# A change to a kernel

A Trainium2 kernel in raw Bass. Each change is traced through the code before it is run; then its result is given, and at the end why.

## The inputs

From the reference program:

~~~python
D_MODEL = 1024
BATCH = 1
SEQ = 256
DEPTH = 2
DEC_BATCH = 8
DEC_SEQ = 1
PAST_LEN = 2048
PAGE_SIZE = 128
MIX_WIDTH = D_MODEL
HG_WIDTH = MIX_WIDTH // 2
HG_HEADS = 4
HG_DK = HG_WIDTH // HG_HEADS
HG_DV = HG_WIDTH // HG_HEADS
HG_CHUNK = 64
LRU_WIDTH = MIX_WIDTH - HG_WIDTH
LRU_BLOCKS = 8
LRU_BW = LRU_WIDTH // LRU_BLOCKS
LRU_C = 8.0
CONV_K = 4
IN_WIDTH = 4 * HG_WIDTH + 2 * LRU_WIDTH
D_FF = 2816
N_EXPERTS = 8
TOP_K = 2
D_FF_EXPERT = 3584
N_DENSE = (DEPTH + 1) // 2
N_MOE = DEPTH // 2
EPS = 1e-6
kernel_name = 'hymba_style_hgrn2_rglru_decoder_step'
_drawn_inputs = setup_inputs
def setup_inputs(seed: int = 0) -> dict:
    key = jax.random.key(seed)
    ks = jax.random.split(key, 32)
    f32 = jnp.float32
    def nrm(k, shape, scale):
        return jax.random.normal(k, shape, f32) * scale
    u = jax.random.uniform(ks[15], (DEPTH, LRU_WIDTH), f32, 0.9, 0.999)
    a0 = u ** (1.0 / LRU_C)
    return {
        'x_prompt': nrm(ks[0], (BATCH, SEQ, D_MODEL), 1.0),
        'x_sample': nrm(ks[1], (DEC_BATCH, DEC_SEQ, D_MODEL), 1.0),
        'state_hgrn': nrm(ks[2], (DEPTH, DEC_BATCH, HG_HEADS, HG_DK, HG_DV), 0.3),
        'state_lru': nrm(ks[3], (DEPTH, DEC_BATCH, LRU_WIDTH), 0.5),
        'state_conv': nrm(ks[4], (DEPTH, DEC_BATCH, CONV_K - 1, LRU_WIDTH), 1.0),
        'norm1_g': 1.0 + nrm(ks[5], (DEPTH, D_MODEL), 0.02),
        'w_in': nrm(ks[6], (DEPTH, D_MODEL, IN_WIDTH), D_MODEL ** -0.5),
        'lower_bounds': nrm(ks[7], (DEPTH, HG_WIDTH), 1.0),
        'hg_norm_g': 1.0 + nrm(ks[8], (DEPTH, HG_WIDTH), 0.02),
        'conv_w': nrm(ks[9], (DEPTH, CONV_K, LRU_WIDTH), CONV_K ** -0.5),
        'conv_b': nrm(ks[10], (DEPTH, LRU_WIDTH), 0.01),
        'w_ra': nrm(ks[11], (DEPTH, LRU_BLOCKS, LRU_BW, LRU_BW), LRU_BW ** -0.5),
        'b_ra': nrm(ks[12], (DEPTH, LRU_WIDTH), 0.01),
        'w_ix': nrm(ks[13], (DEPTH, LRU_BLOCKS, LRU_BW, LRU_BW), LRU_BW ** -0.5),
        'b_ix': nrm(ks[14], (DEPTH, LRU_WIDTH), 0.01),
        'lru_lambda': jnp.log(a0) - jnp.log1p(-a0),
        'w_out': nrm(ks[16], (DEPTH, MIX_WIDTH, D_MODEL), MIX_WIDTH ** -0.5),
        'norm2_g': 1.0 + nrm(ks[17], (DEPTH, D_MODEL), 0.02),
        'ffn_w1': nrm(ks[18], (N_DENSE, D_MODEL, D_FF), D_MODEL ** -0.5),
        'ffn_w3': nrm(ks[19], (N_DENSE, D_MODEL, D_FF), D_MODEL ** -0.5),
        'ffn_w2': nrm(ks[20], (N_DENSE, D_FF, D_MODEL), D_FF ** -0.5),
        'router_w': nrm(ks[21], (N_MOE, D_MODEL, N_EXPERTS), D_MODEL ** -0.5),
        'moe_w1': nrm(ks[22], (N_MOE, N_EXPERTS, D_MODEL, D_FF_EXPERT), D_MODEL ** -0.5),
        'moe_w3': nrm(ks[23], (N_MOE, N_EXPERTS, D_MODEL, D_FF_EXPERT), D_MODEL ** -0.5),
        'moe_w2': nrm(ks[24], (N_MOE, N_EXPERTS, D_FF_EXPERT, D_MODEL), D_FF_EXPERT ** -0.5),
        'final_norm_g': 1.0 + nrm(ks[25], (D_MODEL,), 0.02),
    }
def setup_inputs(seed=0):
    import zlib
    import numpy as np
    out = dict(_drawn_inputs(seed))
    spreads = {}
    factors = {'hg_norm_g': 3.025, 'b_ra': 26.184, 'b_ix': 17.41, 'final_norm_g': 7.863}
    for name, (base, spread) in spreads.items():
        noise = np.random.default_rng([zlib.crc32(name.encode()), seed]).standard_normal(out[name].shape)
        drawn = base * np.exp(spread * noise) if base else spread * noise
        out[name] = __import__('jax').numpy.asarray(drawn.astype(out[name].dtype))
    for name, factor in factors.items():
        out[name] = (out[name] * factor).astype(out[name].dtype)
    return out
~~~

## The kernel

This version passes the check below. Parts that the changes do not touch are left out, as marked.

~~~python
import concourse.bass as bass
from concourse import mybir
from contextlib import ExitStack
F32 = mybir.dt.float32
F32R = mybir.dt.float32r
I32 = mybir.dt.int32
ALU = mybir.AluOpType
ACT = mybir.ActivationFunctionType
AX = mybir.AxisListType
D, P = 1024, 128
DC = D // P
DEPTH = 2
NPROMPT, NSAMPLE = 256, 8
T = NPROMPT + NSAMPLE
HEADS = 4
TAPS = 4
D_FF, D_FFE, EXPERTS = 2816, 3584, 8
EPS = 1e-6
MERGE_ORDER = [4, 5, 6, 7, 0, 1, 2, 3]
SLOTS = P
PRODUCTS = 17
START = 1
GATE_BANK = [2, 3, 5]
TURN_BANK = [2, 3, 5, 6]
STATES_FIRST = 2
NORM_BANK = [4, 4, 0, 4, 4]
TINY, LN_TINY = 1e-19, -43.74911676688687
TOKEN_TILES = [(0, 0, 128), (1, 128, 128), (2, 256, 8)]
RAW, SPLIT = 6, 3
EARLY = [1, 2]
LEVEL_LAG = SPLIT + 4
UNIT = 2048
IN_UNITS, OUT_UNITS = 12, 4
FF_STEPS = D_FF // 256
EX_STEPS = D_FFE // 512
IN_BASE = [0, IN_UNITS + OUT_UNITS + 3 * FF_STEPS]
OUT_BASE = [b + IN_UNITS for b in IN_BASE]
FF_BASE = OUT_BASE[0] + OUT_UNITS
EX_BASE = OUT_BASE[1] + OUT_UNITS
EX_UNITS = 6 * EX_STEPS
IN_COLS = [512, 0, 1024, 2048, 2560, 1536]
V_N1, V_N2, V_NF, V_LB, V_HG, V_CW, V_CB, V_RA, V_IX, V_LAM, V_ROWS = (
    0, 16, 32, 40, 48, 56, 88, 96, 104, 112, 120)
V_SLRU, V_SCONV, V_COLS = 128, 192, 384
O_LRUP, O_CONVP, O_LRUS, O_XRS, O_COLS = 0, 4, 16, 48, 80
def trunk(nc, x_prompt, x_sample, state_hgrn, state_lru, state_conv, norm1_g, w_in, lower_bounds,
# ... lines 47 to 51 left out
    with ctx:
        base0 = (nc.sbuf_base + 31) // 32 * 32
        slab_bytes = (nc.sbuf_usable_end - base0 - 64) // 32 * 32
        ctx.enter_context(nc.sbuf_tensor("slab", [P, slab_bytes // 4], F32))
        places = {}
        def at(name, offset, shape, dt=F32):
            size = 4
            for n in shape:
                size *= n
            assert offset % 32 == 0 and offset + size <= slab_bytes, (name, offset, size)
            places[name] = offset + (size + 31) // 32 * 32
            return nc.alloc_sbuf_tensor_at(name, [P] + list(shape), dt, offset=base0 + offset)
        def end(name):
            return places[name]
# ... lines 66 to 73 left out
        before = at("before", end("iota"), [P])
# ... lines 75 to 79 left out
        HH = end("small")
# ... lines 81 to 83 left out
        WORK = end("h_lo")
        zq = at("zq", WORK, [HEADS, T])
        zf = at("zf", end("zq"), [HEADS, T])
        zv = at("zv", end("zf"), [HEADS, T])
        zg = at("zg", end("zv"), [HEADS, T])
# ... lines 89 to 99 left out
        v_diag = [at("v_diag0", end("v_tok"), [2, HEADS, P], F32R),
                  at("v_diag1", end("key"), [2, HEADS, P], F32R)]
        xc = at("xc", end("k_tok"), [HEADS, T])
        heads = lev[0]
        m_hi = at("m_hi", places["lev0"], [DC, T], F32R)
        m_lo = at("m_lo", places["lev2"], [DC, T], F32R)
        s_fin = at("s_fin", end("xc"), [HEADS, P])
        outs = at("outs", end("s_fin"), [O_COLS])
        outs_t = at("outs_t", end("outs"), [P])
# ... lines 109 to 133 left out
        ps = ctx.enter_context(nc.psum_tensor("ps", [P, 8, 512], F32))
# ... lines 135 to 144 left out
        def sem(name):
            names[name] = ctx.enter_context(nc.semaphore(name))
            return names[name]
# ... lines 148 to 159 left out
        z_done, z_free = sem("z_done"), sem("z_free")
        f_sig, q_sig, g_sig, gelu_in, gelu_sig = (sem("f_sig"), sem("q_sig"), sem("g_sig"),
                                                  sem("gelu_in"), sem("gelu_sig"))
        f_ready, q_ready, cum_ready = sem("f_ready"), sem("q_ready"), sem("cum_ready")
        gelu_ready, vs_high, vs_split = sem("gelu_ready"), sem("vs_high"), sem("vs_split")
        qf_ready, qk_done, st_read = sem("qf_ready"), sem("qk_done"), sem("st_read")
        clamp_ready, ln_ready = sem("clamp_ready"), sem("ln_ready")
        lev_in, lev_exp, lev_ready = sem("lev_in"), sem("lev_exp"), sem("lev_ready")
        sc_done, sc_taken = sem("sc_done"), sem("sc_taken")
        v_turned, v_ready = sem("v_turned"), sem("v_ready")
        kd_in, kd_exp, kd_ready, kd_turned, kd_tok_ready = (
# ... lines 171 to 176 left out
        conv_ready, gates_done, gates_ready = (sem("conv_ready"), sem("gates_done"),
                                               sem("gates_ready"))
# ... lines 179 to 201 left out
        def unit_of(base, i=0):
            return base % RAW, base % SPLIT, 16 * (base // RAW + 1) + 16 * i, base + RAW * i
# ... lines 204 to 206 left out
            def load(base, src, i=0, first=False):
                slot, _, _, u = unit_of(base, i)
                if not first:
                    sp.wait_ge(split, u - RAW + 1)
                shape = list(src.shape)
                dst = raw[:, slot, :].rearrange("p (c n) -> p c n", c=shape[1])
                sp.dma_start(dst, src).then_inc(landed[slot], 16)
# ... lines 214 to 217 left out
            def columns(w, n0, n=256):
                return w.rearrange("(c p) n -> p c n", p=P)[:, :, n0:n0 + n]
            def load_in(l):
                for u in range(IN_UNITS):
                    load(IN_BASE[l] + u, columns(w_in[l], IN_COLS[u // 2] + 256 * (u % 2)),
                         first=IN_BASE[l] + u < RAW)
                for u in range(OUT_UNITS):
                    load(OUT_BASE[l] + u, columns(w_out[l], 256 * u))
# ... lines 226 to 245 left out
            def load_up(base, e, n0, i):
                for k, w in enumerate((ew1, ew3)):
                    for half in range(2):
                        load(base + 2 * k + half,
                             w[:, bass.ds(e * DC + 4 * half, 4), bass.ds(n0, 512)], i)
            def load_down(base, e, s, i):
                for half in range(2):
                    load(base + half,
                         ew2[:, bass.ds(e * (4 * EX_STEPS) + s * 4 + 2 * half, 2), :], i)
            def expert(b, e):
                it = (b * EXPERTS + e) * EX_STEPS
                load_up(EX_BASE, e, 0, it)
                with sp.Fori(1, EX_STEPS) as s:
                    load_up(EX_BASE + 4, e, s * 512, it + s - 1)
                    load_down(EX_BASE + 8, e, s - 1, it + s - 1)
                load_down(EX_BASE + 4 + 6 * (EX_STEPS - 1), e, EX_STEPS - 1, it)
# ... lines 262 to 270 left out
        def _(pool):
            steps = [0]
            def link(ins):
                steps[0] += 1
                ins.then_inc(pool_step, 1)
                pool.wait_ge(pool_step, steps[0])
# ... lines 277 to 280 left out
            pool.memset(eps, EPS).then_inc(pool_step, 1)
            steps[0] = 5
            pool.wait_ge(pool_step, 5)
            link(pool.affine_select(out=ident[:, :], in_=ident[:, :], compare_op=ALU.not_equal,
                                    fill=1.0, base=0, pattern=[[-1, P]], channel_multiplier=1))
            pool.affine_select(out=before[:, :], in_=ones[:, :], compare_op=ALU.is_gt, fill=0.0,
                               base=0, pattern=[[1, P]], channel_multiplier=-1
                               ).then_inc(pool_step, 1)
            pool.affine_select(out=valid, in_=valid, compare_op=ALU.is_gt, fill=0.0, base=T,
                               pattern=[[-P, 3]], channel_multiplier=-1).then_inc(pool_step, 1)
            pool.iota(iota[:, :], pattern=[[1, P]], base=0, channel_multiplier=0,
                      allow_small_or_imprecise_dtypes=True).then_inc(pool_step, 1)
            pool.iota(rank, pattern=[[-1, EXPERTS]], base=EXPERTS, channel_multiplier=0,
                      allow_small_or_imprecise_dtypes=True).then_inc(pool_step, 1)
            pool.iota(xor_st[:, 0, :], pattern=[[0, P]], base=0, channel_multiplier=1
                      ).then_inc(pool_step, 1)
            pool.iota(xor_st[:, 1, :], pattern=[[1, P]], base=0, channel_multiplier=0
                      ).then_inc(pool_step, 1)
            steps[0] += 6
            pool.wait_ge(pool_step, steps[0])
            pool.sem_inc(consts, 1)
            for l in range(DEPTH):
                for k, w in enumerate((w_ra, w_ix)):
                    for half in range(2):
                        rows = slice(64 * half, 64 * half + 64)
                        pool.dma_start(gate_w[rows, l, k, :, rows],
                                       w[l].rearrange("(j two) c d -> two c j d", two=2)[half]
                                       ).then_inc(gw_landed, 16)
            pool.dma_start(rw[:, :, :], router_w[0].rearrange("(c p) e -> p c e", p=P)
                           ).then_inc(rw_landed, 16)
            pool.dma_start(conv_sample[:, :, 0:2, :], state_conv[:, :, 1:3, :]
                           ).then_inc(rows_stored, 16)
            for l in range(DEPTH):
                pool.wait_ge(cum_ready, l + 1)
                for k in range(8):
                    half = 1 << k
                    if k >= 3:
                        pool.wait_ge(sc_done, PRODUCTS * l + (2 * (k - 3) + 4))
                    parts = lambda a: a[:, :, 0:NPROMPT].rearrange(
                        "p h (n two m) -> p h n two m", two=2, m=half)
                    cv, xv = parts(cum), parts(lev[k % 3])
                    mid = cv[:, :, :, 0, half - 1:half].broadcast_to(
                        [P, HEADS, NPROMPT // (2 * half), half])
                    pool.tensor_tensor(xv[:, :, :, 0, :], mid, cv[:, :, :, 0, :], ALU.subtract
                                       ).then_inc(lev_in, 1)
                    pool.tensor_tensor(xv[:, :, :, 1, :], cv[:, :, :, 1, :], mid, ALU.subtract
                                       ).then_inc(lev_in, 1)
                pool.wait_ge(sc_done, PRODUCTS * l + 14)
                pool.tensor_tensor(lev[2][:, :, 0:NPROMPT],
                                   cum[:, :, NPROMPT - 1:NPROMPT].broadcast_to(
                                       [P, HEADS, NPROMPT]), cum[:, :, 0:NPROMPT], ALU.subtract
                                   ).then_inc(kd_in, 1)
                pool.wait_ge(z_free, 4 + 24 * l + 20)
                link(pool.tensor_tensor(zf[:, :, :], zr[:, :, :], zr[:, :, :], ALU.mult))
                link(pool.tensor_scalar(zf[:, :, :], zf[:, :, :], 0.044715, 1.0, ALU.mult,
                                        ALU.add))
                pool.tensor_tensor(zf[:, :, :], zf[:, :, :], zr[:, :, :], ALU.mult
                                   ).then_inc(gelu_in, 1)
                pool.wait_ge(gelu_sig, l + 1)
                pool.tensor_tensor(zr[:, :, :], zr[:, :, :], zf[:, :, :], ALU.mult
                                   ).then_inc(gelu_ready, 1)
                pool.wait_ge(st_landed, 16 * (l + 1))
                for b in range(NSAMPLE):
                    pool.wait_ge(st_read, NSAMPLE * l + b + 1)
                    f_b = forget[:, :, NPROMPT + b:NPROMPT + b + 1].broadcast_to([P, HEADS, P])
                    st = hstate[:, HEADS * b:HEADS * (b + 1), :]
                    pool.tensor_tensor(st, st, f_b, ALU.mult).then_inc(st_decayed, 1)
# ... lines 348 to 379 left out
        def _(act):
            steps = [0]
            def link(ins):
                steps[0] += 1
                ins.then_inc(act_step, 1)
                act.wait_ge(act_step, steps[0])
            def hi(base, i=0):
                r, s, lands, u = unit_of(base, i)
                act.wait_ge(landed[r], lands)
                if not isinstance(u, int) or u >= SPLIT:
                    act.wait_ge(used, u - SPLIT + 1)
                act.activation(w_hi[:, s, :], raw[:, r, :], ACT.Copy).then_inc(hi_made, 1)
# ... lines 392 to 406 left out
            def norm(n, chunk_sum, unit=None):
                for c in range(DC):
                    act.wait_ge(x_sum, chunk_sum(c))
                    act.activation(sq[:, c, :], xT[:, c, :], ACT.Square).then_inc(sq_ready, 1)
                if unit is not None:
                    hi(unit)
                act.wait_ge(ssq_done, n + 1)
                act.activation(rstd[:, 0, :], ps[:, NORM_BANK[n], 0:T], ACT.Sqrt, bias=eps,
                               scale=1.0 / D).then_inc(root_done, 1)
            def norm_hi(n):
                if n in (1, 3):
                    act.wait_ge(st_stored, 16 * ((n + 1) // 2))
                for c in range(DC):
                    act.wait_ge(h_full, DC * n + c + 1)
                    act.activation(h_hi[:, c, :], hF[:, c, :], ACT.Copy).then_inc(h_hi_made, 1)
            def z_out(l, n):
# ... lines 423 to 432 left out
                else:
                    dst = (zf, zq, zv, None, zr, zg)[group]
                    act.activation(dst[:, h, :], bank[:, 0:T], ACT.Copy).then_inc(z_free, 1)
            def mixer(l):
                ib, ob = IN_BASE[l], OUT_BASE[l]
                for u in range(IN_UNITS + SPLIT):
# ... lines 439 to 460 left out
                    if u == SPLIT + 3:
                        zs(8)
                        act.activation(xc[:, :, :], zq[:, :, :], ACT.Sigmoid).then_inc(q_sig, 1)
                        act.wait_ge(clamp_ready, l + 1)
                        act.activation(lev[0][:, :, :], lev[0][:, :, :], ACT.Ln
# ... lines 466 to 485 left out
                def gate(n):
                    act.wait_ge(gates_done, 8 * l + n + 1)
                    j = n % 4
                    bias = vecT[:, (V_RA, V_IX)[n // 4] + 4 * l + j:][:, 0:1]
                    act.activation(lev[1 + n // 4][:, j, :], ps[:, GATE_BANK[n % 3], 0:T],
                                   ACT.Sigmoid, bias=bias).then_inc(gates_ready, 1)
# ... lines 492 to 516 left out
                def merge_high(n):
                    c = MERGE_ORDER[n]
                    act.wait_ge(merged, DC * l + n + 1)
                    src = heads[:, c, :] if c < HEADS else xc[:, c - HEADS, :]
                    act.activation(m_hi[:, c, :], src, ACT.Copy).then_inc(m_hi_made, 1)
                act.wait_ge(o_ready, l + 1)
# ... lines 523 to 538 left out
            def ff_act(s, used_w1):
                act.wait_ge(used, used_w1)
                act.wait_ge(ff_g_done, s)
                act.activation(ff_silu[:, :, :], ps[:, 0:2, 0:T], ACT.Silu
                               ).then_inc(ff_silu_done, 1)
            def ff_high(s, parity):
                act.wait_ge(ff_g_done, s + 1)
                act.activation(ff_hi[:, parity, :, :], ff_g[:, :, :], ACT.Copy
                               ).then_inc(ff_hi_done, 1)
# ... lines 548 to 577 left out
            def gather_high(it):
                for half in range(2):
                    act.wait_ge(gathered, it * 4 + (half + 1))
                    act.activation(xg[:, 0, 4 * half:4 * half + 4, :],
                                   ps[:, 5 + half, :].rearrange("p (c n) -> p c n", c=4),
                                   ACT.Copy).then_inc(xg_hi, 1)
            def y_high(it):
                act.wait_ge(y_gated, it * 2 + 2)
                act.wait_ge(spread, START + it * DC)
                act.activation(y_ex[:, 0, :], y_f[:, :], ACT.Copy).then_inc(y_hi, 1)
# ... lines 588 to 598 left out
                    def silu(s, w1_used):
                        act.wait_ge(used, w1_used)
                        act.wait_ge(g_done, START + s)
                        act.activation(ex_silu[:, :], ps[:, 0, :], ACT.Silu
                                       ).then_inc(silu_done, 1)
                    def turned_high(s):
                        act.wait_ge(g_turned, START + s + 1)
                        act.activation(gT[:, 0, :, :].rearrange("p j n -> p (j n)"), ps[:, 2, :],
                                       ACT.Copy).then_inc(gT_hi, 1)
# ... lines 608 to 628 left out
        def _(dve):
            steps = [0]
            def link(ins):
                steps[0] += 1
                ins.then_inc(dve_step, 1)
                dve.wait_ge(dve_step, steps[0])
            def lo(base, i=0):
                r, s, _, u = unit_of(base, i)
                dve.wait_ge(hi_made, u + 1)
                dve.tensor_tensor(w_lo[:, s, :], raw[:, r, :], w_hi[:, s, :].bitcast(F32),
                                  ALU.subtract).then_inc(split, 1)
            def bc(ap, n):
                return ap.broadcast_to([P, HEADS, n])
# ... lines 642 to 693 left out
            def setup_masks():
                dve.wait_ge(consts, 1)
                link(dve.tensor_tensor(xor_st[:, 2, :], xor_st[:, 0, :], xor_st[:, 1, :],
                                       ALU.bitwise_xor))
                link(dve.tensor_tensor(xor_f[:, 0, :], xor_st[:, 2, :], before[:, :], ALU.mult))
                for k in range(7):
                    link(dve.tensor_scalar(xor_f[:, 1, :], xor_f[:, 0, :], float(1 << k), None,
                                           ALU.is_ge))
                    link(dve.scalar_tensor_tensor(out=masks[:, k, :], in0=xor_f[:, 0, :],
                                                  scalar=float(2 << k), in1=xor_f[:, 1, :],
                                                  op0=ALU.is_lt, op1=ALU.mult))
            def mixer(l):
                ib, ob = IN_BASE[l], OUT_BASE[l]
                v = lambda col: vecT[:, col:col + 1]
                dve.wait_ge(x_sum, 8 if l == 0 else 16 + 8 * FF_STEPS)
                link(dve.memset(zx[:, :, 0:3], 0.0))
                def forget_and_key():
                    dve.wait_ge(f_sig, 2 * l + 2)
                    for h in range(HEADS):
                        k = 4 * l + h
                        link(dve.tensor_scalar(key[:, h, :], lev[1][:, h, :], omlb[:, k:k + 1],
                                               None, ALU.mult))
                        link(dve.tensor_scalar(forget[:, h, :], lev[0][:, h, :],
                                               omlb[:, k:k + 1], lbv[:, k:k + 1],
                                               ALU.mult, ALU.add))
                    dve.sem_inc(f_ready, 1)
                    dve.tensor_scalar(lev[0][:, :, :], forget[:, :, :], TINY, None, ALU.max
                                      ).then_inc(clamp_ready, 1)
                    link(dve.tensor_scalar(lev[1][:, :, :], forget[:, :, :], TINY, None,
                                           ALU.is_lt))
                    link(dve.scalar_tensor_tensor(out=lev[1][:, :, :], in0=zf[:, :, :],
                                                  scalar=-LN_TINY, in1=lev[1][:, :, :],
                                                  op0=ALU.add, op1=ALU.mult))
                def log_forget():
                    dve.wait_ge(q_sig, l + 1)
                    dve.tensor_tensor(zq[:, :, :], zq[:, :, :], xc[:, :, :], ALU.mult
                                      ).then_inc(q_ready, 1)
                    dve.wait_ge(ln_ready, l + 1)
                    link(dve.tensor_tensor(lev[0][:, :, :], lev[0][:, :, :], lev[1][:, :, :],
                                           ALU.add))
                    link(dve.memset(lev[1][:, 0, 0:NPROMPT], 1.0))
                    for h in range(HEADS):
                        link(dve.tensor_tensor_scan(cum[:, h, 0:NPROMPT],
                                                    lev[1][:, 0, 0:NPROMPT],
                                                    lev[0][:, h, 0:NPROMPT], 0.0, ALU.mult,
                                                    ALU.add))
                    dve.sem_inc(cum_ready, 1)
                def level_finish(k):
                    half, x = 1 << k, lev[k % 3]
                    parts = lambda a: a[:, :, 0:NPROMPT].rearrange(
                        "p h (n two m) -> p h n two m", two=2, m=half)
                    xv, qv, kv = parts(x), parts(zq), parts(key)
                    dve.wait_ge(lev_exp, 8 * l + k + 1)
                    dve.tensor_tensor(xv[:, :, :, 0, :], xv[:, :, :, 0, :], kv[:, :, :, 0, :],
                                      ALU.mult).then_inc(lev_ready, 1)
                    dve.tensor_tensor(xv[:, :, :, 1, :], xv[:, :, :, 1, :], qv[:, :, :, 1, :],
                                      ALU.mult).then_inc(lev_ready, 1)
                def take(n, c, k):
                    dve.wait_ge(sc_done, PRODUCTS * l + n + 1)
                    bank = ps[:, 4 + n % 4, :].rearrange("p (h t) -> p h t", h=HEADS)
                    if k is None:
                        ins = dve.tensor_tensor(sc[:, c, :, :], bank, bc(ident[:, None, :], P),
                                                ALU.mult)
                    elif k == 7:
                        ins = dve.tensor_copy(sc[:, c, :, :], bank)
                    else:
                        ins = dve.copy_predicated(sc[:, c, :, :], bc(masks[:, k:k + 1, :], P),
                                                  bank)
                    ins.then_inc(sc_taken, 1)
                def conv(j):
                    if j == 0:
                        dve.wait_ge(z_free, 4 + 24 * l + 16)
                    link(dve.tensor_scalar(xc[:, j, 0:NPROMPT], zx[:, j, 0:NPROMPT],
                                           v(V_CW + 16 * l + j), v(V_CB + 4 * l + j),
                                           ALU.mult, ALU.add))
                    for tap in range(1, TAPS):
                        link(dve.scalar_tensor_tensor(
                            out=xc[:, j, 0:NPROMPT], in0=zx[:, j, tap:tap + NPROMPT],
                            scalar=v(V_CW + 16 * l + 4 * tap + j), in1=xc[:, j, 0:NPROMPT],
                            op0=ALU.mult, op1=ALU.add))
                xs = outs[:, O_XRS:O_XRS + 32].rearrange("p (b j) -> p j b", j=HEADS)
                qk = tmp[:, 32:64].rearrange("p (j b) -> p j b", j=4)
                own = tmp[:, 64:96].rearrange("p (j b) -> p j b", j=4)
                xcs, part = xc[:, :, NPROMPT:T], tmp[:, 0:32].rearrange("p (j b) -> p j b", j=4)
                def conv_samples():
                    old = vecT[:, V_SCONV + 96 * l:V_SCONV + 96 * l + 96].rearrange(
                        "p (b t j) -> p t j b", t=3, j=HEADS)
                    for tap in range(TAPS):
                        w = bc(vecT[:, V_CW + 16 * l + 4 * tap:V_CW + 16 * l + 4 * tap + 4, None],
                               8)
                        src = old[:, tap] if tap < 3 else xs
                        link(dve.tensor_tensor(part if tap else xcs, src, w, ALU.mult))
                        if tap:
                            link(dve.tensor_tensor(xcs, xcs, part, ALU.add))
                    link(dve.tensor_tensor(xcs, xcs,
                                           bc(vecT[:, V_CB + 4 * l:V_CB + 4 * l + 4, None], 8),
                                           ALU.add))
                    cp = outs[:, O_CONVP:O_CONVP + 12].rearrange("p (t j) -> p j t", j=HEADS)
                    link(dve.tensor_copy(cp, zx[:, :, NPROMPT:NPROMPT + 3]))
                    dve.sem_inc(conv_ready, 1)
                def sample_queries():
                    dve.wait_ge(q_ready, l + 1)
                    qs, ks = zq[:, :, NPROMPT:T], key[:, :, NPROMPT:T]
                    link(dve.tensor_tensor(qk, qs, ks, ALU.mult))
                    dve.tensor_tensor(qs, qs, forget[:, :, NPROMPT:T], ALU.mult
                                      ).then_inc(qf_ready, 1)
                for u in range(IN_UNITS + SPLIT):
                    if u >= EARLY[l]:
                        lo(ib + u)
                    if l == 0 and u == SPLIT - 1:
                        setup()
                    if l == 0 and u == SPLIT:
                        setup_masks()
                    if l == 0 and u == SPLIT + 2:
                        setup_rates()
                    if u == SPLIT + 1:
                        forget_and_key()
                    if u == SPLIT + 3:
                        log_forget()
                    if u >= LEVEL_LAG:
                        k = u - LEVEL_LAG
                        level_finish(k)
                        if k == 1:
                            take(0, 0, None)
                            take(1, 1, None)
                            dve.wait_ge(sc_taken, PRODUCTS * l + 2)
                        if k >= 1:
                            take(2 * k, 0, k - 1)
                            take(2 * k + 1, 1, k - 1)
                            dve.wait_ge(sc_taken, PRODUCTS * l + 2 * k + 2)
                    if u == 9:
                        sample_queries()
                    if 10 <= u < 14:
                        conv(u - 10)
                    if u == 13:
                        conv_samples()
                x = lev[2][:, :, 0:NPROMPT]
                dve.wait_ge(vs_high, l + 1)
                dve.tensor_tensor(vs[:, 1, :, :], zv[:, :, NPROMPT:T], vs[:, 0, :, :].bitcast(F32),
                                  ALU.subtract).then_inc(vs_split, 1)
                dve.wait_ge(kd_exp, l + 1)
                dve.tensor_tensor(x, x, key[:, :, 0:NPROMPT], ALU.mult).then_inc(kd_ready, 1)
                take(16, 2, 7)
                dve.wait_ge(g_sig, l + 1)
                link(dve.tensor_tensor(zg[:, :, :], zg[:, :, :], cum[:, :, :], ALU.mult))
                dve.wait_ge(gates_ready, 8 * (l + 1))
                link(dve.tensor_tensor(lev[2][:, :, :], lev[2][:, :, :], xc[:, :, :], ALU.mult))
                dve.wait_ge(decay_ready, 8 * (l + 1))
                link(dve.tensor_tensor(cum[:, :, :], lev[1][:, :, :], lev[1][:, :, :], ALU.mult))
                dve.scalar_tensor_tensor(out=zx[:, :, :], in0=cum[:, :, :], scalar=1.0,
                                         in1=zx[:, :, :], op0=ALU.add, op1=ALU.mult
                                         ).then_inc(om_ready, 1)
                def new_state(b):
                    dve.wait_ge(kv_done, NSAMPLE * l + b + 1)
                    dve.wait_ge(st_decayed, NSAMPLE * l + b + 1)
                    for h in range(HEADS):
                        st = hstate[:, HEADS * b + h, :]
                        dve.scalar_tensor_tensor(
                            out=st, in0=ps[:, 5 + b % 3, P * h:P * h + P],
                            scalar=key[:, h, NPROMPT + b:NPROMPT + b + 1], in1=st,
                            op0=ALU.mult, op1=ALU.add).then_inc(st_new, 1)
                dve.wait_ge(om_root, l + 1)
                link(dve.tensor_tensor(lev[2][:, :, :], lev[2][:, :, :], zx[:, :, :], ALU.mult))
                for j in range(HEADS):
                    link(dve.tensor_tensor_scan(xc[:, j, 0:NPROMPT], lev[1][:, j, 0:NPROMPT],
                                                lev[2][:, j, 0:NPROMPT], 0.0, ALU.mult, ALU.add))
                dve.wait_ge(qk_done, l + 1)
                link(dve.tensor_tensor(own, ps[:, 5, 0:HEADS * NSAMPLE].rearrange(
                    "p (j b) -> p j b", j=4), zv[:, :, NPROMPT:T], ALU.mult))
                dve.wait_ge(o_done, l + 1)
                link(dve.tensor_copy(heads[:, :, :], ps[:, 0:4, 0:T]))
                dve.tensor_tensor(heads[:, :, NPROMPT:T], heads[:, :, NPROMPT:T], own, ALU.add
                                  ).then_inc(o_ready, 1)
                h0 = vecT[:, V_SLRU + 32 * l:V_SLRU + 32 * l + 32].rearrange("p (b j) -> p j b",
                                                                            j=HEADS)
                link(dve.tensor_tensor(xcs, h0, lev[1][:, :, NPROMPT:T], ALU.mult))
# ... lines 870 to 872 left out
                dve.tensor_copy(outs[:, O_LRUP:O_LRUP + 4, None],
                                xc[:, :, NPROMPT - 1:NPROMPT]).then_inc(rows_in, 1)
                dve.wait_ge(rows_in, l + 1)
                dve.wait_ge(gelu_ready, l + 1)
                link(dve.tensor_tensor(xc[:, :, :], xc[:, :, :], zr[:, :, :], ALU.mult))
                dve.sem_inc(merged, HEADS)
                def merge_low(n):
                    c = MERGE_ORDER[n]
                    dve.wait_ge(m_hi_made, DC * l + n + 1)
                    src = heads[:, c, :] if c < HEADS else xc[:, c - HEADS, :]
                    dve.tensor_tensor(m_lo[:, c, :], src, m_hi[:, c, :].bitcast(F32),
                                      ALU.subtract).then_inc(m_split, 1)
# ... lines 885 to 913 left out
            def ff_gate(s, parity, w3_used):
                dve.wait_ge(used, w3_used)
                dve.wait_ge(ff_silu_done, s + 1)
                dve.wait_ge(ff_split, s)
                dve.tensor_tensor(ff_g[:, :, :], ff_silu[:, :, :], ps[:, 2:4, 0:T], ALU.mult
                                  ).then_inc(ff_g_done, 1)
                dve.wait_ge(ff_hi_done, s + 1)
                dve.tensor_tensor(ff_lo[:, parity, :, :], ff_g[:, :, :],
                                  ff_hi[:, parity, :, :].bitcast(F32), ALU.subtract
                                  ).then_inc(ff_split, 1)
            def ff_add(tiles, chunks=range(DC)):
                for c in chunks:
                    dve.wait_ge(y_done, tiles + (DC + c + 1))
                    dve.wait_ge(x_sum, tiles + (16 + c - 7))
                    dve.tensor_tensor(xT[:, c, :], xT[:, c, :], ps[:, 4 + c % 4, 0:T], ALU.add
                                      ).then_inc(x_sum, 1)
            def ff_step(i, k, add, first=False):
                b = FF_BASE + 2 + 3 * k
                s = i * 2 + (k + 1)
                lo(b, i)
                ff_gate(s - 1, k, i * RAW + (b if first else b - 1))
                if add:
                    ff_add((s - 2) * DC)
                lo(b + 1, i)
                lo(b + 2, i)
# ... lines 939 to 966 left out
            def turned_tokens_low(n):
                t, half = n // 2, n % 2
                rows = TOKEN_TILES[t][2]
                cols = slice(512 * half, 512 * half + 512)
                dve.wait_ge(ht_hi, n + 1)
                dve.tensor_tensor(h_tok[0:rows, 1, t, cols], ps[0:rows, TURN_BANK[n % 4], :],
                                  h_tok[0:rows, 0, t, cols].bitcast(F32), ALU.subtract
                                  ).then_inc(ht_split, 1)
            def first_best(src, sel, best):
                link(dve.tensor_reduce(best[:, :, 0:1], src, AX.X, ALU.max))
                link(dve.tensor_tensor(E1, src, b3(best), ALU.is_equal))
                link(dve.tensor_tensor(W, E1, rank3, ALU.mult))
                link(dve.tensor_reduce(E1[:, :, 0:1], W, AX.X, ALU.max))
                link(dve.tensor_tensor(sel, W, b3(E1), ALU.is_equal))
# ... lines 981 to 1021 left out
            def make_pick(it, column):
                dve.wait_ge(pickT_done, START + it)
                for t in range(3):
                    dve.tensor_scalar(pick[:, t, :], iota[:, :],
                                      place[:, t, bass.ds(column, 1)], None, ALU.is_equal
                                      ).then_inc(pick_ready, 1)
            def gather_low(it):
                for half in range(2):
                    dve.wait_ge(gathered, it * 4 + (3 + half))
                    dve.tensor_copy(xg[:, 1, 4 * half:4 * half + 4, :],
                                    ps[:, 5 + half, :].rearrange("p (c n) -> p c n", c=4)
                                    ).then_inc(xg_lo, 1)
            def y_gate(it):
                dve.wait_ge(used, it * EX_UNITS + EX_BASE)
                dve.wait_ge(pickT_ready, START + it * 2)
                dve.wait_ge(y_split, START + it)
                for half in range(2):
                    dve.tensor_scalar(y_f[:, 512 * half:512 * half + 512], ps[:, 3 + half, :],
                                      gslot, None, ALU.mult).then_inc(y_gated, 1)
            def y_low(it):
                dve.wait_ge(y_hi, it + 1)
                dve.tensor_tensor(y_ex[:, 1, :], y_f[:, :], y_ex[:, 0, :].bitcast(F32),
                                  ALU.subtract).then_inc(y_split, 1)
            def add(it, c):
                dve.wait_ge(spread, START + it * DC + (c + 1))
                dve.wait_ge(added, START + it * DC + c)
                dve.tensor_tensor(xT[:, c, :], xT[:, c, :], ps[:, 5 + c % 2, 0:T],
                                  ALU.add).then_inc(added, 1)
# ... lines 1050 to 1062 left out
                    def gate(s, w3_used):
                        dve.wait_ge(used, w3_used)
                        dve.wait_ge(silu_done, s + 1)
                        dve.wait_ge(g_turned, START + s)
                        dve.tensor_tensor(ex_g[:, :], ex_silu[:, :], ps[:, 1, :], ALU.mult
                                          ).then_inc(g_done, 1)
                    def turned_low(s):
                        dve.wait_ge(gT_hi, s + 1)
                        dve.tensor_tensor(gT[:, 1, :, :].rearrange("p j n -> p (j n)"),
                                          ps[:, 2, :],
                                          gT[:, 0, :, :].rearrange("p j n -> p (j n)").bitcast(
                                              F32), ALU.subtract).then_inc(gT_split, 1)
# ... lines 1075 to 1117 left out
        def _(pe):
            def mm3(out, l_hi, l_lo, r_hi, r_lo, start, stop):
                pe.matmul(out, l_hi, r_hi, start=start, stop=False)
                pe.matmul(out, l_hi, r_lo, start=False, stop=False)
                return pe.matmul(out, l_lo, r_hi, start=False, stop=stop)
# ... lines 1123 to 1131 left out
            def norm(n):
                for c in range(DC):
                    pe.wait_ge(sq_ready, DC * n + c + 1)
                    ins = pe.matmul(ps[:, NORM_BANK[n], 0:T], ones[:, :], sq[:, c, :], start=(c == 0),
                                    stop=(c == DC - 1))
                ins.then_inc(ssq_done, 1)
            def project(base, j, bank, x_hi=h_hi, x_lo=h_lo, order=range(DC), parts=None):
                _, s, _, _ = unit_of(base)
                wh = w_hi[:, s, :].rearrange("p (c n) -> p c n", c=DC)
                wl = w_lo[:, s, :].rearrange("p (c n) -> p c n", c=DC)
                cols = slice(P * j, P * j + P)
                for n, c in enumerate(order):
                    if parts:
                        pe.wait_ge(parts[0], parts[1] + n + 1)
                    ins = mm3(ps[:, bank, 0:T], wh[:, c, cols], wl[:, c, cols], x_hi[:, c, :],
                              x_lo[:, c, :], n == 0, n == DC - 1)
                return ins
            def mixer(l, norm_n):
                ib, ob = IN_BASE[l], OUT_BASE[l]
                n = 0
                def scores(left, right, c, across=False):
                    nonlocal n
                    if n >= 4:
                        pe.wait_ge(sc_taken, PRODUCTS * l + n - 3)
                    for h in range(HEADS):
                        rc = 1 if across else c
                        ins = pe.matmul(ps[:, 4 + n % 4, P * h:P * h + P],
                                        left[:, h, P * c:P * c + P],
                                        right[:, h, P * rc:P * rc + P], start=True, stop=True)
                    ins.then_inc(sc_done, 1)
                    n += 1
                def level(k):
                    pe.wait_ge(lev_ready, 16 * l + 2 * k + 2)
                    scores(lev[k % 3], lev[k % 3], 0, across=(k == 7))
                    if k < 7:
                        scores(lev[k % 3], lev[k % 3], 1)
                for u in range(IN_UNITS):
                    pe.wait_ge(split, ib + u + 1)
                    for j in range(2):
                        t = 2 * u + j
                        pe.wait_ge(z_free, 24 * l + t + 1)
                        project(ib + u, j, t % 4,
                                parts=(h_split, DC * norm_n) if t == 0 else None
                                ).then_inc(z_done, 1)
                    pe.wait_ge(z_done, 24 * l + t + 1)
                    pe.sem_inc(used, 1)
                    if u == 5:
                        pe.wait_ge(q_ready, l + 1)
                        scores(key, zq, 0)
                        scores(key, zq, 1)
                    if u >= 5:
                        level(u - 5)
                pe.wait_ge(z_free, 4 + 24 * l + 24)
                for c in range(2):
                    for h in range(HEADS):
                        ins = pe.transpose(ps[:, c, P * h:P * h + P],
                                           zv[:, h, P * c:P * c + P], ident[:, :])
                ins.then_inc(v_turned, 1)
                level(7)
                pe.wait_ge(conv_ready, l + 1)
                pe.wait_ge(gw_landed, 16 * 8)
                for n8 in range(8):
                    j = n8 % 4
                    if n8 >= 3:
                        pe.wait_ge(gates_ready, 8 * l + n8 - 2)
                    pe.matmul(ps[:, GATE_BANK[n8 % 3], 0:T], gate_w[:, l, n8 // 4, j, :],
                              xc[:, j, :], start=True, stop=True).then_inc(gates_done, 1)
                    if n8 == 2:
                        pe.wait_ge(kd_ready, l + 1)
                        pe.wait_ge(sc_taken, PRODUCTS * l + 16)
                        for c in range(2):
                            for h in range(HEADS):
                                ins = pe.transpose(ps[:, 6 + c, P * h:P * h + P],
                                                   lev[2][:, h, P * c:P * c + P], ident[:, :])
                        ins.then_inc(kd_turned, 1)
                pe.wait_ge(v_ready, l + 1)
                pe.wait_ge(kd_tok_ready, l + 1)
                pe.wait_ge(sc_taken, PRODUCTS * (l + 1))
                for h in range(HEADS):
                    for c in range(2):
                        ins = pe.matmul(ps[:, 4, P * h:P * h + P], k_tok[:, c, h, :],
                                        v_tok[:, c, h, :], start=(c == 0), stop=(c == 1))
                ins.then_inc(fin_done, 1)
                pe.wait_ge(gates_ready, 8 * (l + 1))
                for h in range(HEADS):
                    pe.matmul(ps[:, h, 0:P], v_tok[:, 0, h, :], sc[:, 0, h, :], start=True,
                              stop=True)
                    pe.matmul(ps[:, h, P:2 * P], v_tok[:, 0, h, :], sc[:, 2, h, :], start=True,
                              stop=False)
                    pe.matmul(ps[:, h, P:2 * P], v_tok[:, 1, h, :], sc[:, 1, h, :], start=False,
                              stop=True)
                pe.wait_ge(qf_ready, l + 1)
                pe.matmul(ps[:, 5, 0:HEADS * NSAMPLE], ones[:, :], tmp[:, 32:64], start=True,
                          stop=True).then_inc(qk_done, 1)
                pe.wait_ge(st_landed, 16 * (l + 1))
                for b in range(NSAMPLE):
                    for h in range(HEADS):
                        col = NPROMPT + b
                        ins = pe.matmul(ps[:, h, col:col + 1], hstate[:, HEADS * b + h, :],
                                        zq[:, h, col:col + 1], start=True, stop=True)
                    ins.then_inc(st_read, 1)
                pe.wait_ge(st_read, NSAMPLE * (l + 1))
                pe.sem_inc(o_done, 1)
                def spread_value(b):
                    pe.wait_ge(diag_ready, 2 * (NSAMPLE * l + b + 1))
                    if b < 3:
                        pe.wait_ge(o_root, l + 1)
                    else:
                        pe.wait_ge(st_new, HEADS * (NSAMPLE * l + b - 2))
                    for part in range(2):
                        ins = pe.matmul(ps[:, 5 + b % 3, :], ones_r[:, :],
                                        v_diag[b % 2][:, part, :, :].rearrange("p h v -> p (h v)"),
                                        start=(part == 0), stop=(part == 1))
                    ins.then_inc(kv_done, 1)
# ... lines 1246 to 1280 left out
            def up(base, i, bank):
                pe.wait_ge(split, i * RAW + (base + 1))
                for j in range(2):
                    ins = project(base, j, bank + j)
                ins.then_inc(used, 1)
# ... lines 1286 to 1322 left out
            def turn_tokens(n):
                t, half = n // 2, n % 2
                _, t0, rows = TOKEN_TILES[t]
                if n >= 4:
                    pe.wait_ge(ht_split, n - 3)
                for c in range(4):
                    ins = pe.transpose(ps[0:rows, TURN_BANK[n % 4], P * c:P * c + P],
                                       hF[:, 4 * half + c, t0:t0 + rows], ident[:, :])
                ins.then_inc(ht_turned, 1)
# ... lines 1332 to 1347 left out
            def gather(it, part):
                pe.wait_ge(pick_ready, it * 3 + 3)
                for half in range(2):
                    if part:
                        pe.wait_ge(xg_hi, it * 2 + (half + 1))
                    for c in range(4):
                        for t in range(3):
                            ins = pe.matmul(ps[:, 5 + half, P * c:P * c + P],
                                            h_tok[:, part, t, (4 * half + c) * P:
                                                  (4 * half + c + 1) * P],
                                            pick[:, t, :], start=(t == 0), stop=(t == 2))
                    ins.then_inc(gathered, 1)
            def scatter(it, c):
                if c == 0:
                    pe.wait_ge(pickT_ready, START + it * 2)
                    pe.wait_ge(y_split, START + it + 1)
                    pe.wait_ge(xg_lo, it * 2 + 2)
                if c >= 2:
                    pe.wait_ge(added, START + it * DC + (c - 1))
                pe.matmul(ps[:, 5 + c % 2, 0:T], y_ex[:, 0, c * P:(c + 1) * P],
                          pickT[:, :], start=True, stop=False)
                pe.matmul(ps[:, 5 + c % 2, 0:T], y_ex[:, 1, c * P:(c + 1) * P],
                          pickT[:, :], start=False, stop=True).then_inc(spread, 1)
# ... lines 1371 to 1377 left out
                    def up_half(base, i, bank, half):
                        _, sl, _, _ = unit_of(base)
                        wh = w_hi[:, sl, :].rearrange("p (c n) -> p c n", c=4)
                        wl = w_lo[:, sl, :].rearrange("p (c n) -> p c n", c=4)
                        pe.wait_ge(split, i * RAW + (base + 1))
                        for c in range(4):
                            k = 4 * half + c
                            ins = mm3(ps[:, bank, :], xg[:, 0, k, :], xg[:, 1, k, :],
                                      wh[:, c, :], wl[:, c, :], k == 0, k == DC - 1)
                        ins.then_inc(used, 1)
                    def turn(s):
                        pe.wait_ge(g_done, START + s + 1)
                        pe.wait_ge(gT_split, START + s)
                        for j in range(4):
                            ins = pe.transpose(ps[:, 2, P * j:P * j + P],
                                               ex_g[:, P * j:P * j + P], ident[:, :])
                        ins.then_inc(g_turned, 1)
# ... lines 1395 to 1474 left out
_INS = ['x_prompt', 'x_sample', 'state_hgrn', 'state_lru', 'state_conv', 'norm1_g', 'w_in',
# ... lines 1476 to 1478 left out
_OUTS = [(1, 256, 1024), (8, 1, 1024), (2, 1, 4, 128, 128), (2, 1, 512), (2, 1, 3, 512),
         (2, 8, 4, 128, 128), (2, 8, 512), (2, 8, 3, 512)]
def kernel(**inputs):
# ... lines 1482 to 1487 left out
    for name in _INS:
        a = _np.ascontiguousarray(inputs[name])
        arrays[f"in_{name}_dram"] = a
        args.append(nc.dram_tensor(f"in_{name}_dram", a.shape, _mybir.dt.from_np(a.dtype),
                                   kind="ExternalInput").ap())
    for i, shape in enumerate(_OUTS):
        args.append(nc.dram_tensor(f"out_{i}_dram", shape, _mybir.dt.float32,
# ... lines 1495 to 1499 left out
~~~

## The check

Each version is built for the chip and then run in the instruction-level simulator with its race detector on. The run must end, and the outputs must be finite and agree with the reference within bounds. A version can fail by a data race, a semaphore race, a deadlock, NaN or inf, wrong values, a read of memory that it has not written, or a refusal by the build. The simulator fills memory that was never written with NaN and refuses most reads of bytes that still belong to an earlier tile. The race detector takes semaphore waits and drains, with what follows from them, as order. Queue order serves between TensorE's matmuls and transposes, except in the row-tile case below; on another engine it does not order a compute instruction's write after an earlier compute instruction's read, whatever the distance. It also counts as data races, when nothing orders them, two engines on one PSUM bank and 32-partition quadrant, reads included; two matmuls from different row tiles of one tiling mode into one bank and quadrant; and two Pool instructions in which different Q7 cores both read or both write the same 16 partitions, the cores being counted from each operand's start partition. A wait on an engine's compute instruction covers its earlier compute instructions. Most reads of SBUF or PSUM bytes last written under another tensor's name are refused, padding included.

## Change 1, to the kernel above

~~~diff
--- before.py
+++ after.py
@@ -311,6 +311,9 @@
             pool.dma_start(conv_sample[:, :, 0:2, :], state_conv[:, :, 1:3, :]
                            ).then_inc(rows_stored, 16)
             for l in range(DEPTH):
+                pool.wait_ge(q_sig, l + 1)
+                pool.tensor_tensor(zq[:, :, :], zq[:, :, :], xc[:, :, :], ALU.mult
+                                   ).then_inc(q_ready, 1)
                 pool.wait_ge(cum_ready, l + 1)
                 for k in range(8):
                     half = 1 << k
@@ -725,9 +728,6 @@
                                                   scalar=-LN_TINY, in1=lev[1][:, :, :],
                                                   op0=ALU.add, op1=ALU.mult))
                 def log_forget():
-                    dve.wait_ge(q_sig, l + 1)
-                    dve.tensor_tensor(zq[:, :, :], zq[:, :, :], xc[:, :, :], ALU.mult
-                                      ).then_inc(q_ready, 1)
                     dve.wait_ge(ln_ready, l + 1)
                     link(dve.tensor_tensor(lev[0][:, :, :], lev[0][:, :, :], lev[1][:, :, :],
                                            ALU.add))
@@ -739,6 +739,8 @@
                                                     ALU.add))
                     dve.sem_inc(cum_ready, 1)
                 def level_finish(k):
+                    if k == 0:
+                        dve.wait_ge(q_ready, l + 1)
                     half, x = 1 << k, lev[k % 3]
                     parts = lambda a: a[:, :, 0:NPROMPT].rearrange(
                         "p h (n two m) -> p h n two m", two=2, m=half)
@@ -791,6 +793,10 @@
                     cp = outs[:, O_CONVP:O_CONVP + 12].rearrange("p (t j) -> p j t", j=HEADS)
                     link(dve.tensor_copy(cp, zx[:, :, NPROMPT:NPROMPT + 3]))
                     dve.sem_inc(conv_ready, 1)
+                def take_level(k):
+                    take(2 * k + 2, 0, k)
+                    take(2 * k + 3, 1, k)
+                    dve.wait_ge(sc_taken, PRODUCTS * l + 2 * k + 4)
                 def sample_queries():
                     dve.wait_ge(q_ready, l + 1)
                     qs, ks = zq[:, :, NPROMPT:T], key[:, :, NPROMPT:T]
@@ -817,10 +823,8 @@
                             take(0, 0, None)
                             take(1, 1, None)
                             dve.wait_ge(sc_taken, PRODUCTS * l + 2)
-                        if k >= 1:
-                            take(2 * k, 0, k - 1)
-                            take(2 * k + 1, 1, k - 1)
-                            dve.wait_ge(sc_taken, PRODUCTS * l + 2 * k + 2)
+                        if k >= 2:
+                            take_level(k - 2)
                     if u == 9:
                         sample_queries()
                     if 10 <= u < 14:
@@ -833,6 +837,7 @@
                                   ALU.subtract).then_inc(vs_split, 1)
                 dve.wait_ge(kd_exp, l + 1)
                 dve.tensor_tensor(x, x, key[:, :, 0:NPROMPT], ALU.mult).then_inc(kd_ready, 1)
+                take_level(6)
                 take(16, 2, 7)
                 dve.wait_ge(g_sig, l + 1)
                 link(dve.tensor_tensor(zg[:, :, :], zg[:, :, :], cum[:, :, :], ALU.mult))
@@ -1179,16 +1184,18 @@
                         pe.wait_ge(q_ready, l + 1)
                         scores(key, zq, 0)
                         scores(key, zq, 1)
-                    if u >= 5:
-                        level(u - 5)
+                    if u >= 6:
+                        level(u - 6)
                 pe.wait_ge(z_free, 4 + 24 * l + 24)
                 for c in range(2):
                     for h in range(HEADS):
                         ins = pe.transpose(ps[:, c, P * h:P * h + P],
                                            zv[:, h, P * c:P * c + P], ident[:, :])
                 ins.then_inc(v_turned, 1)
+                level(6)
                 level(7)
                 pe.wait_ge(conv_ready, l + 1)
+                pe.wait_ge(sc_taken, PRODUCTS * l + 14)
                 pe.wait_ge(gw_landed, 16 * 8)
                 for n8 in range(8):
                     j = n8 % 4
~~~

### Trace

1. Hunks in order.
- Pool, start of each `l`: waits `q_sig`, then `zq = zq * xc`, increments `q_ready`.
- DVE `log_forget`: that product, its `q_sig` wait and its `q_ready` increment go.
- DVE `level_finish(0)`: waits `q_ready >= l+1`.
- DVE `take_level(k)`: takes 2k+2 and 2k+3, then waits `sc_taken` 17l+2k+4.
- DVE loop: `take_level(k - 2)` for k>=2 replaces level k-1; `take_level(6)` goes before `take(16, 2, 7)`.
- PE: `level(u - 6)` for u>=6; `level(6)` follows the v transposes; a wait `sc_taken >= 17l+14` precedes the gates. Banks 4–7 and 2, 3, 5, buffers `lev[k%3]`.

2. Legality of the moved product. `zq` and `xc` are SBUF F32 of shape [128, 4, 264], and Pool has no PSUM operand here. All operands start at partition 0, so each Q7 core works on its own 16 partitions. Nothing next to it on Pool (`conv_sample` DMA before, `lev` subtractions after) shares bytes with `zq` or `xc`.

3. Are the inputs ready? ACT issues the Sigmoid from `zq` to `xc` with `.then_inc(q_sig, 1)`. The Pool wait covers that instruction and ACT's earlier `z_out` copies into `zq`. In-place write of `zq` follows the Sigmoid's read by the same wait.

4. Who overwrites `xc` while Pool reads it? DVE `conv(0)` writes `xc` at u=10. DVE passed `level_finish(0)` at u=7, with its `dve.wait_ge(q_ready, l + 1)`. The Pool read is therefore complete, and ACT's write is ordered through it.

5. Who reads `zq` afterwards? `level_finish` reads `zq` behind that same wait. `sample_queries` at u=9 has its own. PE at u=5 waits `q_ready` before `scores(key, zq, 0)`.

6. Suspicion: PE also reads `key`, which DVE writes, and the old `q_ready` came from DVE. Is `key` still ordered? `forget_and_key` runs at DVE u=4 with each `key` write under `link`. PE at u=5 first runs `pe.wait_ge(split, ib + 6)`, which needs `lo(ib + 5)` at DVE u=5, later in DVE's stream. That wait covers the `key` writes. It also covers DVE's earlier reads of banks 4–7 from the FFN `ff_add` before the unguarded products 0–3 of layer 1.

7. Removed `q_sig` wait in `log_forget`: does something else rest on it? `ln_ready` stays, and ACT issues the Ln after the Sigmoid. So the wait on `ln_ready` covers the Sigmoid too.

8. Semaphore totals. `q_ready` still gets one increment per layer, now all from Pool, with waits of 1 and 2. `sc_taken` still gets 17: two diagonals, fourteen for levels 0–6, and one for level 7. PE's `sc_done` is also 17. The increments stay in order on one engine each.

9. Index check. Level m is products 2m+2 and 2m+3. `take_level(0)` takes 2 and 3 with mask 0 and ends at `sc_taken` 4. `take_level(6)` takes 14 and 15 with mask 6 and ends at 16. Each bank is 4 + n%4 on both sides. Predicated writes into one `sc` plane stay separated by the wait ending each `take_level`.

10. Deadlock, first trips. DVE u=7: `lo(ib+7)` needs `hi`, which needs `used` 5, given by PE u=4; `level_finish(0)` follows Pool and ACT. PE u=6 runs `level(0)` on `lev_ready` 2, with no `sc_taken` wait for n=2, 3. DVE u=8 needs `used` 6, finishes level 1, then takes 0 and 1, produced at PE u=5. PE u=7 runs `level(1)`, n=4, 5, on `sc_taken` 1 and 2. DVE u=9 needs `used` 7, incremented before `level(0)`, and takes level 0.

11. Middle trip. DVE u=11 needs `used` 9, incremented at PE u=8 after `level(1)`. `level_finish(4)` depends on Pool's `sc_done` 6, level 1. `take_level(2)` needs PE u=8's `level(2)`, which waits on `lev_ready` 6 from DVE u=9 and `sc_taken` 3 and 4 from u=9. All earlier.

12. Last trips. DVE u=14 needs `used` 12, PE u=11, after `level(4)` (`lev_ready` 10 from u=11, `sc_taken` 8 from u=11). `level_finish(7)` needs Pool's `sc_done` 12, level 4, done. `take_level(5)` needs PE u=11's `level(5)`: `lev_ready` 12 and `sc_taken` 10, both from DVE u=12. PE `level(6)` needs `lev_ready` 14 (u=13) and `sc_taken` 11, 12 (u=13). `level(7)` needs `lev_ready` 16 and `sc_taken` 13, both from u=14.

13. Tail. Pool's state-decay input waits `sc_done` 14, which is level 5, not the deferred level 6, so `kd_exp` need not wait for `level(6)`. DVE then gives `kd_ready` before `take_level(6)`; PE's wait `sc_taken` 16 for the kd transposes comes after both level products are issued. No cycle forms in the printed lines. ACT's exponential order in `mixer` and part of `z_out` are left out.

14. Does Pool's new position hold PE back? PE at u=5 formerly needed Pool's level 0 terms anyway, and Pool's `cum_ready` already follows `q_sig` through Ln. DVE's route to `cum_ready` contains no `q_ready` wait, so Pool and DVE do not wait on each other there.

15. Reuse of `lev`. Pool writes level k after `sc_done` 2(k-3)+4, the second product of level k-3, whose buffer is the same. kd in `lev[2]` comes after level 5. The deferred level 6 sits in `lev[0]`, next written in the printed lines by the `heads` copy after `o_done`, an increment behind PE's `st_read` wait. Level 7's `lev[1]` is overwritten by ACT `gate` after `gates_done`, which covers PE's earlier products.

16. PSUM collision question. Gate n8=2 writes bank 5, last used by product 13 (level 5), whose DVE read has moved to u=14, past `conv_ready` at u=13. The PSUM page of the Trainium skill makes two engines on one bank and quadrant a collision, so order is essential. `pe.wait_ge(sc_taken, PRODUCTS * l + 14)` supplies it: products 0–13 are taken. Banks 2 and 3 belong to z, behind `z_free`. kd transposes on banks 6 and 7 follow `sc_taken` 16; the final state on bank 4 follows 17.

17. `sc` consumers wait `sc_taken` 17(l+1) before the output matmuls, covering the late `take_level(6)`. Layer 1's first `take` waits for a later PE `sc_done`, which covers layer 0's reads of `sc`. The mask arithmetic is unchanged, so values should agree.

18. Weighing. The riskiest accesses are PE's read of `key` under a `q_ready` that no longer comes from DVE, closed by `pe.wait_ge(split, ib + u + 1)`, and gate bank 5, closed by the added wait on 14. No printed place yields a race or a cycle; the residual risk is in ACT's unseen lines. A pass is expected.

Verdict before the run: it passes the check (chance of passing: 87 in 100).

### Result

The version passed the check.

## Why change 1 passed

A near version failed with a data race:

~~~text
PsumBankConflict: PSUM bank conflict (core 0): PE WRITE(ps) and the earlier DVE READ(ps) both use PSUM bank 5, partitions 0-31, and nothing orders them: the earlier instruction is DVE instruction #172 and engine PE is only synchronized with DVE instructions through #171.
Prior Instruction I-1868 : DVE CopyPredicated wait:S[sc_done]>=14 out=[dt.float32@sc_77_set+512:[[1536, 128], [1, 512]]] in=[dt.int32@masks_57_set+640:[[896, 128], [0, 4], [1, 128]], dt.float32@ps_set+2560:[[4096, 128], [1, 512]]]  update:S[sc_taken]++1
[cut]
~~~

From that version to this one:

~~~diff
--- before.py
+++ after.py
@@ -312,4 +312,7 @@
                            ).then_inc(rows_stored, 16)
             for l in range(DEPTH):
+                pool.wait_ge(q_sig, l + 1)
+                pool.tensor_tensor(zq[:, :, :], zq[:, :, :], xc[:, :, :], ALU.mult
+                                   ).then_inc(q_ready, 1)
                 pool.wait_ge(cum_ready, l + 1)
                 for k in range(8):
@@ -726,7 +729,4 @@
                                                   op0=ALU.add, op1=ALU.mult))
                 def log_forget():
-                    dve.wait_ge(q_sig, l + 1)
-                    dve.tensor_tensor(zq[:, :, :], zq[:, :, :], xc[:, :, :], ALU.mult
-                                      ).then_inc(q_ready, 1)
                     dve.wait_ge(ln_ready, l + 1)
                     link(dve.tensor_tensor(lev[0][:, :, :], lev[0][:, :, :], lev[1][:, :, :],
@@ -740,4 +740,6 @@
                     dve.sem_inc(cum_ready, 1)
                 def level_finish(k):
+                    if k == 0:
+                        dve.wait_ge(q_ready, l + 1)
                     half, x = 1 << k, lev[k % 3]
                     parts = lambda a: a[:, :, 0:NPROMPT].rearrange(
@@ -1194,4 +1196,5 @@
                 level(7)
                 pe.wait_ge(conv_ready, l + 1)
+                pe.wait_ge(sc_taken, PRODUCTS * l + 14)
                 pe.wait_ge(gw_landed, 16 * 8)
                 for n8 in range(8):
~~~

The fragile place is PSUM bank 5. The third gate matmul (`n8 == 2`) writes `ps[:, GATE_BANK[n8 % 3], 0:T]`, which is bank 5. Score product 13, the second of level 5, used the same bank (4 + 13 % 4).

In the kernel before the change, DVE took product 13 at u = 13 ahead of `conv_samples()`, so `pe.wait_ge(conv_ready, l + 1)` covered that read. With `take_level(k - 2)` the read moves to u = 14, after `conv_ready` is raised. `level(7)` waits only for `sc_taken` 17l + 13, which is products 0 to 12.

The added `pe.wait_ge(sc_taken, PRODUCTS * l + 14)` supplies the missing take. The near version lacks it, and its message names the pair: a DVE `CopyPredicated` waiting `S[sc_done]>=14` (product 13) against a PE write on bank 5, with PE synchronized only through #171, the instruction before #172. The rule comes from the check and the message. The PSUM page of the Trainium skill agrees that two engines on one bank and quadrant at once collide on the chip; no chip run is shown.

The other differing lines move the `zq` product to Pool. DVE's `q_ready` wait in `level_finish(0)` precedes `conv(0)`, so `xc` is not overwritten early. PE's read of `key` is ordered by its `split` wait.

The trace in hindsight. The forecast was right. Step 16 decided it: it found product 13 on bank 5, its DVE read moved to u = 14 past `conv_ready`, and the added wait for 14 takes. The near version's message confirms that pair and its count.

The values for `sc_taken`, `sc_done`, `lev_ready` and `used` in steps 10 to 13 come out the same on recount.

Steps 13 and 18 left ACT's exponential order in `mixer` open, since those lines are not printed. The pass settles in the simulator that no deadlock arises there, and that moving the product to Pool raises no race on `key` or `xc`.

To carry over. When the drain of a PSUM bank is moved later in one engine's stream, recheck each later writer of that bank: a signal such as `conv_ready` that used to follow the drain may now precede it, and the writer must then be ordered after the drain again, for example by a wait on the drain's own count or on a later compute instruction of that engine.
